# A change to a kernel

A Trainium2 kernel in raw Bass. Each change is traced through the code before it is run; then its result is given, and at the end why.

## The inputs

From the reference program:

~~~python
D_MODEL = 1024
BATCH = 1
SEQ = 1024
DEPTH = 1
CHUNK = 64
Q_BLOCK = 128
A_HEADS = 8
A_HEAD_DIM = 64
A_WIDTH = A_HEADS * A_HEAD_DIM
B_HEADS = 8
B_Q_RANK = 256
B_KV_RANK = 128
B_NOPE = 64
B_ROPE = 32
B_V_DIM = 64
B_WIDTH = B_HEADS * B_V_DIM
ROPE_BASE = 10000.0
FFN_HIDDEN = 2816
NORM_EPS = 1e-6
NEG_INF = -1e30
IN_SIZES = (A_WIDTH, A_WIDTH, A_WIDTH, A_HEADS, B_Q_RANK, B_KV_RANK, B_ROPE, D_MODEL, D_MODEL)
IN_WIDTH = 3 * A_WIDTH + A_HEADS + B_Q_RANK + B_KV_RANK + B_ROPE + 2 * D_MODEL
DEPTH_2 = 2
N_A_LAYERS = (DEPTH_2 + 1) // 2
N_B_LAYERS = DEPTH_2 // 2
DEEPNORM_ALPHA = (2.0 * DEPTH_2) ** 0.25
DEEPNORM_BETA = (8.0 * DEPTH_2) ** -0.25
LN_EPS = 1e-5
RMS_EPS = 1e-5
GLA_HEADS = 4
GLA_DK_TOTAL = D_MODEL // 2
GLA_DV_TOTAL = D_MODEL
GLA_DK = GLA_DK_TOTAL // GLA_HEADS
GLA_DV = GLA_DV_TOTAL // GLA_HEADS
GLA_GATE_RANK = 16
GLA_GATE_TAU = 16.0
GLA_CHUNK = 64
GLA_IN = 2 * GLA_DK_TOTAL + 2 * GLA_DV_TOTAL + GLA_GATE_RANK
SWA_HEAD_DIM = 128
def setup_inputs(seed=0):
    out = dict(first_inputs(seed))
    for name, value in second_inputs(seed + 1).items():
        if name != "x":
            out[name + "_2"] = value
    return out
def setup_inputs(seed=0):
    import zlib
    import numpy as np
    out = dict(_drawn_inputs(seed))
    spreads = {}
    factors = {'norm_mix_g': 2.966,
     'q_a_norm_g': 8.0,
     'kv_a_norm_g': 8.0,
     'b_gate': 8.0,
     'gla_b_a2_2': 6.138,
     'gla_norm_g_2': 27.221,
     'norm_ffn_g': 3.665}
    for name, (base, spread) in spreads.items():
        noise = np.random.default_rng([zlib.crc32(name.encode()), seed]).standard_normal(out[name].shape)
        drawn = base * np.exp(spread * noise) if base else spread * noise
        out[name] = __import__('jax').numpy.asarray(drawn.astype(out[name].dtype))
    for name, factor in factors.items():
        out[name] = (out[name] * factor).astype(out[name].dtype)
    return out
~~~

## The kernel

This version passes the check below. Parts that the changes do not touch are left out, as marked.

~~~python
from contextlib import ExitStack, contextmanager
import numpy as np
import concourse.bass as bass
from concourse import mybir
ALU = mybir.AluOpType
ACT = mybir.ActivationFunctionType
F32 = mybir.dt.float32
F32R = mybir.dt.float32r
BF16 = mybir.dt.bfloat16
I32 = mybir.dt.int32
AX = mybir.AxisListType.X
P = 128
T = 1024
TT = T // P
D = 1024
DC = D // P
HALF = 512
JOB = 1024
# ... lines 19 to 25 left out
FFN_GROUPS = (8, 8, 6)
# ... lines 27 to 32 left out
for _n, _w in VEC_SIZES:
    VEC[_n] = (sum(w for _, w in VEC.values()), _w)
NVEC = sum(w for _, w in VEC.values())
# ... lines 36 to 39 left out
J_MIX = J_LQ + 8
J_WO = J_MIX + 24
J_FFN = J_WO + 8
J_ALR = J_FFN + sum(2 * g + 8 for g in FFN_GROUPS)
J_GLA = J_ALR + 1
J_GG = J_GLA + 16
J_GO = J_GG + 8
J_SWA = J_GO + 8
J_SG = J_SWA + 36
J_SO = J_SG + 8
NJOBS = J_SO + 8
SWA_DIL = (1, 4, 8)
# ... lines 52 to 75 left out
def slot(j):
    return j % 2
def strided_tokens(x, d, m):
    if d == 1:
        return x[:, :, m * P:(m + 1) * P]
    per = T // d
    v = x.rearrange("p c (i r) -> p c r i", r=d)
    return v[:, :, m * P // per, m * P % per:m * P % per + P]
def permuted(x, d):
# ... lines 85 to 91 stand in the diff
            return nc.alloc_sbuf_tensor_at(name, shape, dt, offset=int(base + kb * 1024)).ap()
        size = 207 * 1024
        arena = ctx.enter_context(nc.sbuf_tensor("arena", [P, size // 4], F32))
        base = 16512
        sems = {}
        def S(name):
            if name not in sems:
                sems[name] = ctx.enter_context(nc.semaphore(name))
            return sems[name]
        ps = ctx.enter_context(nc.psum_tensor("ps", [P, 8, HALF], F32))
        def banks(b, n=2):
            return ps[:, b:b + n, :].rearrange("p a b -> p (a b)")
        wh = [sb_at(f"wh{s}", [P, JOB], 4 * s, F32R) for s in range(2)]
        wl = [sb_at(f"wl{s}", [P, JOB], 8 + 4 * s, F32R) for s in range(2)]
# ... lines 106 to 122 left out
        Z = 108.25
# ... lines 124 to 132 left out
        va = sb_at("va", [P, TT, 512], Z + 36)
        ya = sb_at("ya", [P, TT, 512], Z + 52)
# ... lines 135 to 137 left out
        pt = [sb_at(f"pt{s}", [P, TT, P], Z + 84 + 4 * s) for s in range(2)]
# ... lines 139 to 142 left out
        yb = sb_at("yb", [P, TT, 512], Z + 68)
        vb = sb_at("vb", [P, TT, P], Z + 92)
# ... lines 145 to 149 left out
        mh = sb_at("mh", [P, DC, T], 24, F32R)
        ml = sb_at("ml", [P, DC, T], 56, F32R)
        h = sb_at("h", [P, DC, T], Z)
        fh = sb_at("fh", [P, DC, T], Z + 32, F32R)
        fl = sb_at("fl", [P, DC, T], Z + 64, F32R)
        hidh = sb_at("hidh", [P, DC, T], 24, F32R)
        hidl = sb_at("hidl", [P, DC, T], 56, F32R)
# ... lines 157 to 162 left out
        gv = sb_at("gv", [P, TT, 256], 66)
# ... lines 164 to 168 left out
        ogh = sb_at("ogh", [P, DC, T], 24, F32R)
        ogl = sb_at("ogl", [P, DC, T], 56, F32R)
        u = sb_at("u", [P, DC, T], Z)
        x3h = sb_at("x3h", [P, DC, T], 24, F32R)
        x3l = sb_at("x3l", [P, DC, T], 56, F32R)
# ... lines 174 to 178 left out
        wv = sb_at("wv", [P, TT, P], Z + 92)
# ... lines 180 to 184 left out
        sgh = sb_at("sgh", [P, DC, T], Z + 32, F32R)
        sgl = sb_at("sgl", [P, DC, T], Z + 64, F32R)
# ... lines 187 to 191 left out
        cq_c = cols[:, 104:168].rearrange("p (t h) -> p t h", t=TT)
# ... lines 193 to 202 left out
        def _(sp):
            def load(j, s):
                sp.dma_start(stage[s], wpack[j]).then_inc(S(f"w_staged{s}"), 16)
            load(0, 0)
            load(1, 1)
            with sp.Fori(1, NJOBS // 2) as i:
                for s in range(2):
                    sp.wait_ge(S("w_ready"), 2 * i + s - 1)
                    sp.dma_start(stage[s], wpack[bass.ds(2 * i + s, 1)].rearrange("a p n -> (a p) n"))\
                      .then_inc(S(f"w_staged{s}"), 16)
            if NJOBS % 2:
                sp.wait_ge(S("w_ready"), NJOBS - 2)
                load(NJOBS - 1, 0)
        @block.gpsimd
        def _(pool):
            def split(j, s, rounds, first=False):
                pool.wait_ge(S(f"w_staged{s}"), 16 * (rounds + 1))
                if not first:
                    pool.wait_ge(S("job_done"), j - 1)
                pool.sem_inc(S("go_pool"), 1)
                pool.tensor_copy(wh[s], stage[s]).then_inc(S("w_hi"), 1)
                pool.wait_ge(S("w_hi"), j + 1)
                pool.tensor_tensor(wl[s], stage[s], wh[s].bitcast(F32), ALU.subtract).then_inc(S("w_ready"), 1)
# ... lines 226 to 230 left out
            if NJOBS % 2:
                split(NJOBS - 1, 0, NJOBS // 2)
        @block.tensor
# ... lines 234 to 242 stand in the diff
                    for q in range(2):
                        t = slice(q * HALF, (q + 1) * HALF)
                        pe.matmul(ps[0:m, b + q, :], wh[s][:, w], hi[:, k, t], start=k == 0, stop=False)
                        pe.matmul(ps[0:m, b + q, :], wh[s][:, w], lo[:, k, t], start=False, stop=False)
# ... lines 247 to 253 stand in the diff
                for k in range(nk):
                    a, b = pairs(k)
                    xa, xb = (hi[:, k], lo[:, k]) if toks is None else (hi[:, k, toks], lo[:, k, toks])
                    pe.matmul(dst, xa, a, start=k == 0, stop=False)
                    pe.matmul(dst, xa, b, start=False, stop=False)
                    last = pe.matmul(dst, xb, a, start=False, stop=k == nk - 1)
                return last
            def column_sums(need, bank=7, c0=0, src=None):
                src = acc if src is None else src
                pe.wait_ge(*need)
                for t in range(TT):
# ... lines 265 to 273 left out
            for g in range(2):
                pe.wait_ge(S("w_ready"), 2 * g + 2)
                for t in range(TT):
                    n = g * TT + t
                    if n >= 4:
                        pe.wait_ge(S("va_free"), n - 3)
                    last = token_mm(ps[:, n % 4, 0:256], xh, xl,
                                    lambda k: (wh[k // 4][:, (k % 4) * 256:(k % 4) * 256 + 256],
                                               wl[k // 4][:, (k % 4) * 256:(k % 4) * 256 + 256]),
                                    8, slice(t * P, (t + 1) * P))
                    last.then_inc(S("va_full"), 1)
                pe.wait_ge(S("va_full"), g * TT + TT)
                pe.sem_inc(S("job_done"), 2)
                if g == 0:
                    spread((S("diag"), 1), 4, ta)
            for c in range(4):
                if c < 2:
                    pe.wait_ge(S("va_free"), 2 * TT)
                else:
                    pe.wait_ge(S("lat_free"), c - 1)
                gemm(J_LAT + c, slot(J_LAT + c), 2 * (c % 2), xh, xl)
            column_sums((S("cq_ss"), 1), 7, 0, tb)
            column_sums((S("ckv_ss"), 1), 6, 0, acc)
            spread((S("diag"), 2), 4, ta)
            spread((S("diag"), 3), 6, tb)
            pe.wait_ge(S("c_ready"), 1)
# ... lines 300 to 305 stand in the diff
                    a, t = STEPS[s]
                    q, k, mask = heads(a)
                    if s >= 2:
# ... lines 309 to 345 left out
            with pe.Fori(0, 4) as c:
# ... lines 347 to 349 left out
                for n in range(2):
                    gemm(J_QK + 2 * c + n, n, 2 * n, xh, xl)
                pe.wait_ge(S("a_qkread"), 2 * c + 2)
# ... lines 353 to 358 stand in the diff
                pe.wait_ge(S("b_yread"), 16 * c)
                pe.wait_ge(S("b_p"), 16 * c)
                gemm(J_LQ + 2 * c, 0, 0, cqh, cql, nk=2, use=False).then_inc(S("b_q0"), 1)
                gemm(J_LQ + 2 * c, 0, 2, cqh, cql, nk=2, w0=256)
                gemm(J_LQ + 2 * c + 1, 1, 4, cqh[:, 2:3, :], cql[:, 2:3, :], nk=1, use=False).then_inc(S("b_k"), 1)
                for t in range(TT):
                    last = token_mm(ps[:, 6 + t // 4, (t % 4) * P:(t % 4 + 1) * P], cqh[:, 2:3, :], cql[:, 2:3, :],
                                    lambda k: (wh[1][:, P:2 * P], wl[1][:, P:2 * P]), 1, slice(t * P, (t + 1) * P))
                last.then_inc(S("job_done"), 1)
                pe.wait_ge(S("b_gread"), 2 * c + 2)
# ... lines 369 to 374 stand in the diff
                if n >= 4:
                    pe.wait_ge(S("yt_read"), n - 3)
                for t in range(4):
                    last = pe.transpose(ps[:, n % 4, t * P:(t + 1) * P], y[:, 4 * q + t, c * P:(c + 1) * P], ident)
                last.then_inc(S("yt"), 1)
            with pe.Fori(0, 4) as i:
                for u in range(2):
# ... lines 382 to 384 left out
                    pe.wait_ge(S("mix_free"), 4 * i + 2 * u)
                    gemm(j, (3 * u) % 2, 0, xh, xl)
                    gemm(j + 1, (3 * u + 1) % 2, 2, xh, xl)
# ... lines 388 to 412 stand in the diff
                    gate_up(i)
# ... lines 414 to 427 stand in the diff
            pe.wait_ge(S("c_a2"), 16)
            for a in range(4):
                if a >= 2:
# ... lines 431 to 435 left out
            s0 = slot(J_GLA)
            with pe.Fori(0, 4) as i:
                pe.wait_ge(S("gla_b"), 4)
                pe.wait_ge(S("g_norm"), 2 * i)
                gemm(J_GLA + 4 * i, s0, 0, fh, fl)
                gemm(J_GLA + 4 * i + 1, 1 - s0, 2, fh, fl)
                pe.wait_ge(S("w_ready"), J_GLA + 4 * i + 4)
                for t in range(TT):
                    last = token_mm(ps[:, 4 + t // 2, (t % 2) * 256:(t % 2 + 1) * 256], fh, fl,
                                    lambda k: tuple(w[(s0, 1 - s0)[k // 4]][:, (k % 4) * 256:(k % 4) * 256 + 256]
                                                    for w in (wh, wl)), 8, slice(t * P, (t + 1) * P))
# ... lines 447 to 449 left out
                pe.sem_inc(S("job_done"), 2)
# ... lines 451 to 490 left out
                        last.then_inc(S("g_o"), 1)
                column_sums((S("g_ss"), i + 1))
                spread((S("diag"), i + 6), 4, ge1)
# ... lines 494 to 535 stand in the diff
                        s = 32 * gi + x
                        k0, nb, mask = swa_keys(d, m)
                        if s >= 4:
                            pe.wait_ge(S("w_oread"), 96 * j + s - 3)
                        dst = ps[:, 4 + s % 4, 0:nb * P]
                        pe.matmul(dst, wq[hd % 2][:, m * P:(m + 1) * P], wk[:, k0:k0 + nb * P], start=True, stop=False)
                        pe.matmul(dst, identb, mask, start=False, stop=True).then_inc(S("w_s"), 1)
                    def tr(x):
                        hd, m = steps[x]
# ... lines 545 to 551 left out
                    def pv(x):
                        hd, m = steps[x]
# ... lines 554 to 560 left out
                    pe.wait_ge(S("w_e"), 15 * j + E0 + 1)
                    swa_gemm(6 * gi + 2, 0)
                    pe.wait_ge(S("wv_read"), 6 * j + 2 * gi + 2)
                    swa_gemm(6 * gi + 3, 2)
                    for x in range(-3, 32):
                        if 0 <= x + 1 < 32:
                            tr(x + 1)
                        if x + 3 < 32:
                            hd, m = steps[x + 3]
# ... lines 570 to 578 stand in the diff
                    for m in range(TT):
                        last = pe.transpose(ps[0:4, 2 * gi + m // 4, (m % 4) * P:(m % 4 + 1) * P],
                                            cols[:, 32 * gi + m:32 * gi + m + 25:8], ident)
                    last.then_inc(S("w_lt"), 1)
                pe.wait_ge(S("w_wt"), j + 1)
                for n in range(12):
                    hd, gi = n // 3, n % 3
                    if n >= 4:
                        pe.wait_ge(S("w_used"), 12 * j + n - 3)
                    for q in range(2):
                        last = pe.matmul(ps[:, 2 * (n % 4) + q, :], ident[0:4, hd:hd + 1].broadcast_to([4, P]),
                                         lt[:, gi, q * HALF:(q + 1) * HALF], start=True, stop=True)
# ... lines 591 to 604 stand in the diff
            ch = Tally(S("act_chain"))
            act.dma_start(vec_sb, vecs).then_inc(S("c_vec"), 16)
            act.dma_start(ident, consts[:, 0:P]).then_inc(S("c_in"), 16)
            act.dma_start(keep01, consts[:, 6 * P:7 * P]).then_inc(S("c_in"), 16)
            act.dma_start(tb[:, 0:5 * P], consts[:, P:6 * P]).then_inc(S("c_in"), 16)
            act.dma_start(krope[64:128, :].bitcast(I32), pos).then_inc(S("c_pos"), 16)
            for c in range(DC):
                act.dma_start(xin[:, c, :], xT[c * P:(c + 1) * P, :]).then_inc(S(f"x_in{c // 2}"), 16)
# ... lines 613 to 626 left out
            for n in range(2 * TT):
                g, t = n // TT, n % TT
# ... lines 629 to 631 left out
                if n == TT - 1:
# ... lines 633 to 646 left out
            act.activation(az, az, ACT.Ln, bias=1.0).then_inc(S("fl"), 1)
            act.wait_ge(S("c_ready"), 1)
            act.dma_start(cscr, krope[0:8, :]).then_inc(S("c_out"), 16)
            for c in range(3):
                act.wait_ge(S("cqx"), c + 1)
# ... lines 652 to 657 stand in the diff
                        kw = (STEPS[s][1] + 1) * P
                        t = (ta, tb)[s % 2]
                        act.wait_ge(S(tag + "_m"), 16 * c + s + 1)
                        if s >= 2:
# ... lines 662 to 681 left out
            with act.Fori(0, 4) as c:
                act.wait_ge(S("c_out"), 16)
                act.wait_ge(S("cqh"), 3)
                act.wait_ge(S("cqn"), 3)
                act.wait_ge(S("a_m"), 16 * c)
                for a in range(2):
# ... lines 688 to 693 stand in the diff
                act.activation(kb[a][64:96, :], krope[64:96, :], ACT.Copy).then_inc(S("kb_rope"), 1)
            with act.Fori(0, 4) as c:
                for a in range(2):
                    act.wait_ge(*((S("job_done"), 2 * c + J_LQ + 1) if a else (S("b_q0"), c + 1)))
                    act.activation(qb[a][0:64, :], ps[0:64, 2 * a:2 * a + 2, :].rearrange("p a b -> p (a b)"), ACT.Copy)
                act.wait_ge(S("b_k"), c + 1)
                for a in range(2):
                    act.activation(kb[a][0:64, :], ps[64 * a:64 * a + 64, 4:6, :].rearrange("p a b -> p (a b)"), ACT.Copy)
# ... lines 702 to 707 stand in the diff
                if n == 0:
                    act.wait_ge(S("b_yread"), 64)
                if n == 8:
                    act.wait_ge(S("yt"), 8)
                act.activation(hi[:, c, q * HALF:(q + 1) * HALF], ps[:, n % 4, :], ACT.Copy).then_inc(S("yth"), 1)
            with act.Fori(0, 8) as i:
                for n, (t, name) in enumerate(((ta, "bg_a"), (tb, "bg_b"))):
# ... lines 715 to 720 stand in the diff
            for c in range(DC):
                act.activation(mh[:, c, :], merged[:, c, :], ACT.Copy).then_inc(S("m_hi"), 1)
            for c in range(DC):
                act.wait_ge(S("h_new"), c + 1)
                if c:
                    act.wait_ge(S("ffn_ss"), c)
                act.activation(fh[:, c, :], h[:, c, :], ACT.Copy, scale=vec("g_ffn", c)).then_inc(S("f_hi"), 1)
# ... lines 728 to 730 left out
            n_g = 0
            for gi, g in enumerate(FFN_GROUPS):
                with act.Fori(0, g) as i:
                    n = i + n_g
                    act.wait_ge(S("gu_g"), n + 1)
# ... lines 736 to 738 left out
                    act.activation(hidh[:, bass.ds(i, 1), :].rearrange("p a b -> p (a b)"), acc, ACT.Copy)\
                       .then_inc(S("hid_hi"), 1)
                n_g += g
            for c in range(DC):
                act.wait_ge(S("d_read"), 16 + c + 1)
                if c:
# ... lines 745 to 750 stand in the diff
            for a in range(4):
                act.wait_ge(S("gz_abs"), a + 1)
                ch.link(act, act.activation(ge1, ge1, ACT.Exp))
                act.activation(ge1, ge1, ACT.Ln, bias=1.0).then_inc(S("gz_ln"), 1)
            with looped(act, 4, ch, 0) as i:
# ... lines 756 to 760 left out
                for t in range(TT):
# ... lines 762 to 787 left out
            with act.Fori(0, 8) as i:
                act.wait_ge(S("gg_g"), i + 1)
# ... lines 790 to 792 left out
                act.activation(ogh[:, bass.ds(i, 1), :].rearrange("p a b -> p (a b)"), acc, ACT.Copy)\
                   .then_inc(S("gg_hi"), 1)
            def layer_norm(l, dst):
# ... lines 796 to 799 left out
                    act.activation((ta, tb)[c % 2], u[:, c, :], ACT.Square).then_inc(S("ln_sq"), 1)
                for c in range(DC):
                    act.wait_ge(S("ln_t"), 8 * l + c + 1)
# ... lines 803 to 808 stand in the diff
            act.dma_start(sin2, rope2[:, T:2 * T]).then_inc(S("c_rope2"), 16)
            with act.Fori(0, 2) as j:
                for gi, d in enumerate(SWA_DIL):
# ... lines 812 to 814 left out
                    for q in range(2):
                        act.wait_ge(*((S("job_done"), J_SWA + 18 * j + 6 * gi + 2) if q else
                                      (S("wv_half"), 3 * j + gi + 1)))
                        act.activation(wv[:, 4 * q:4 * q + 4, :].rearrange("p a b -> p (a b)"), ps[:, 2 + q, :],
                                       ACT.Copy).then_inc(S("wv_read"), 1)
                    for x in range(34):
                        s = 32 * gi + x
                        if x < 32:
                            nb = swa_keys(d, x % TT)[1]
# ... lines 824 to 829 left out
                        if 1 <= x <= 32:
                            r = s - 1
                            nb = swa_keys(d, (x - 1) % TT)[1]
# ... lines 833 to 837 left out
                        if x >= 2:
                            r = s - 2
                            act.wait_ge(S("w_o"), 96 * j + r + 1)
                            hd, m = (x - 2) // TT, (x - 2) % TT
                            dst = strided_tokens(og[:, 4 * gi + hd:4 * gi + hd + 1, :], d, m)[:, 0]
# ... lines 843 to 845 left out
                for gi, d in enumerate(SWA_DIL):
# ... lines 847 to 859 left out
            with act.Fori(0, 4) as i:
                for n in range(2):
                    act.wait_ge(S("job_done"), J_SG + 2 * i + n + 1)
                    act.wait_ge(S("sg_m"), 2 * i + n)
# ... lines 864 to 866 left out
                    act.activation(sgh[:, bass.ds(2 * i + n, 1), :].rearrange("p a b -> p (a b)"), acc, ACT.Copy)\
# ... lines 868 to 874 left out
        def _(dve):
# ... lines 876 to 888 left out
            def diagonal(dst, col, sig):
                TTn(dst.rearrange("p (t q) -> p t q", t=TT), ident.unsqueeze(1).broadcast_to([P, TT, P]),
                    col.unsqueeze(2).broadcast_to([P, TT, P]), ALU.mult).then_inc(sig, 1)
# ... lines 892 to 901 left out
            rsqrt_cols((S("col_sums"), 1), ps[:, 7, 0:TT], TT, 1.0 / D, EPS, rc)
# ... lines 903 to 923 left out
            for c in range(3):
                dve.wait_ge(S("job_done"), J_LAT + c + 1)
# ... lines 926 to 931 left out
            rsqrt_cols((S("col_sums"), 2), ps[:, 7, 0:TT], TT, 1.0 / 256, EPS, y_c[:, 8:16])
            diagonal(ta, y_c[:, 8:16], S("diag"))
            rsqrt_cols((S("col_sums"), 3), ps[:, 6, 0:TT], TT, 1.0 / P, EPS, y_c[:, 16:24])
            dve.wait_ge(S("col_sums"), 2)
            diagonal(tb, y_c[:, 16:24], S("diag"))
            dve.wait_ge(S("job_done"), J_LAT + 4)
# ... lines 938 to 949 left out
            for c in range(3):
# ... lines 951 to 954 left out
                if c == 1:
                    dve.wait_ge(S("fl"), 1)
                    L(STT(z, z, 0.0, az, ALU.min, ALU.subtract))
                    dve.tensor_tensor_scan(cT, ones[0:8, 0:1].broadcast_to([8, T]), z, 0.0, ALU.mult, ALU.add)\
                       .then_inc(S("c_ready"), 1)
            for c in range(3):
# ... lines 961 to 966 stand in the diff
                        kw = (STEPS[s][1] + 1) * P
                        t = (ta, tb)[s % 2]
                        dve.wait_ge(S(tag + "_s"), 16 * c + s + 1)
# ... lines 970 to 979 left out
            with looped(dve, 4, ch, 32) as c:
                dve.wait_ge(S("job_done"), 2 * c + J_QK + 1)
                STT(qs, banks(0), 0.125, rs, ALU.mult, ALU.mult).then_inc(S("a_qkread"), 1)
                dve.wait_ge(S("job_done"), 2 * c + J_QK + 2)
                TTn(ks, banks(2), rs, ALU.mult).then_inc(S("a_qkread"), 1)
                dve.wait_ge(S("nc_in"), 32 * c + 32)
                def scores(s, kw, t, sc):
                    if s >= 2:
                        dve.wait_ge(S("a_pt"), GROUPS * c + FIRST_GROUP[s - 1])
                    a, m = STEPS[s]
                    cqcol = cq_c[:, m, bass.ds(2 * c + a, 1)]
# ... lines 991 to 996 stand in the diff
                    q = ps[:, 2 * a:2 * a + 2, :]
                    ro, sw = slice(64, 96), slice(96, 128)
                    TTn(ta[ro, :], q[sw].rearrange("p a b -> p (a b)"), sin1[sw, :], ALU.mult)
# ... lines 1000 to 1002 left out
                dve.wait_ge(S("kb_rope"), 2)
                def scores(s, kw, t, sc):
                    mx = t_c[:, s % 2:s % 2 + 1]
# ... lines 1006 to 1011 stand in the diff
                dve.wait_ge(S("yth"), n + 1)
                TTn(lo[:, c, t], ps[:, n % 4, :], hi[:, c, t].bitcast(F32), ALU.subtract).then_inc(S("yt_read"), 1)
            dve.wait_ge(S("yt_read"), 16)
            with looped(dve, 8, ch, 2) as i:
                dve.wait_ge(S("mix_done"), i)
                for n, t in enumerate((ta, tb)):
                    dve.wait_ge(S("job_done"), 3 * i + J_MIX + n + 1)
                    TTn(t, banks(2 * n), rs, ALU.mult).then_inc(S("mix_free"), 1)
                dve.wait_ge(S("job_done"), 3 * i + J_MIX + 3)
                for n, t in enumerate((ta, tb)):
# ... lines 1022 to 1027 stand in the diff
            L(dve.memset(acc, 0.0))
            for c in range(DC):
                dve.wait_ge(S(f"x_in{c // 2}"), 64)
                dve.wait_ge(S("job_done"), J_WO + c + 1)
                TTn(h[:, c, :], h[:, c, :], banks(2 * (c % 2)), ALU.add).then_inc(S("h_new"), 1)
                dve.wait_ge(S("h_new"), c + 1)
                dve.wait_ge(S("f_hi"), c + 1)
                STT(fl[:, c, :], h[:, c, :], vec("g_ffn", c), fh[:, c, :].bitcast(F32), ALU.mult, ALU.subtract)
                dve.wait_ge(S("h_sq"), c + 1)
                TTn(acc, acc, ta, ALU.add).then_inc(S("ffn_ss"), 1)
                dve.wait_ge(S("ffn_ss"), c + 1)
            rsqrt_cols((S("col_sums"), 4), ps[:, 7, 0:TT], TT, 1.0 / D, EPS, rc)
            diagonal(tb, rc, S("diag"))
            dve.wait_ge(S("rs_ready"), 2)
            j0, n_g, n_d = J_FFN, 0, 0
            for gi, g in enumerate(FFN_GROUPS):
                with looped(dve, g, ch, 1) as i:
                    n = i + n_g
                    dve.wait_ge(S("hid_ready"), n)
                    dve.wait_ge(S("job_done"), 2 * i + j0 + 1)
                    TTn(ta, banks(0), rs, ALU.mult).then_inc(S("gu_g"), 1)
                    dve.wait_ge(S("job_done"), 2 * i + j0 + 2)
                    TTn(acc, banks(2), rs, ALU.mult).then_inc(S("gu_u"), 1)
# ... lines 1051 to 1054 left out
                    TTn(hidl[:, bass.ds(i, 1), :].rearrange("p a b -> p (a b)"), acc,
                        hidh[:, bass.ds(i, 1), :].rearrange("p a b -> p (a b)").bitcast(F32), ALU.subtract)\
                        .then_inc(S("hid_ready"), 1)
                n_g += g
                j0 += 2 * g
                if gi < len(FFN_GROUPS) - 1:
                    with dve.Fori(0, 4) as i:
                        for n in range(2):
                            hc = h[:, bass.ds(2 * i + n, 1), :].rearrange("p a b -> p (a b)")
                            dve.wait_ge(S("job_done"), 2 * i + n + j0 + 1)
                            TTn(hc, hc, banks(2 * n), ALU.add).then_inc(S("d_read"), 1)
                    dve.wait_ge(S("d_read"), 8 * (gi + 1))
                j0 += 8
            j0 -= 8
            dve.wait_ge(S("hid_ready"), n_g)
            L(dve.memset(acc, 0.0))
            for c in range(DC):
                dve.wait_ge(S("job_done"), j0 + c + 1)
                TTn(h[:, c, :], h[:, c, :], banks(2 * (c % 2)), ALU.add).then_inc(S("d_read"), 1)
                dve.wait_ge(S("d_read"), 16 + c + 1)
                dve.wait_ge(S("f2_hi"), c + 1)
                STT(fl[:, c, :], h[:, c, :], vec("g_fin", c), fh[:, c, :].bitcast(F32), ALU.mult, ALU.subtract)
# ... lines 1077 to 1082 stand in the diff
            dve.wait_ge(S("job_done"), J_ALR + 1)
            TTn(ta[0:16, :], banks(0)[0:16, :], rs[0:16, :], ALU.mult).then_inc(S("alr"), 1)
            L(dve.memset(resets, 1.0))
            L(dve.memset(resets[:, 0:T:P], 0.0))
# ... lines 1087 to 1100 left out
            def decay_keys(t):
                at = t * P
                for lo, n, w in ((0, 4, 64), (4, 4, P)):
                    ref = gb[:, at + 16 * lo + 7:at + 16 * (lo + n):16].unsqueeze(2).broadcast_to([P, n, w])
                    yield by(gkr[t % 2][:, 0:256] if lo == 0 else gkr[t % 2][:, 256:768], w), ref, \
                        [x[:, at:at + w].unsqueeze(1).broadcast_to([P, n, w]) for x in (gb, gk)]
            with looped(dve, 4, ch, 16) as i:
                dve.wait_ge(S("g_norm"), 2 * i)
                dve.wait_ge(S("job_done"), 4 * i + J_GLA + 1)
# ... lines 1110 to 1116 left out
                TTn(by(ge1, P), by(gb, P)[:, :, P - 1:P].broadcast_to([P, TT, P]), by(gb, P), ALU.subtract)\
# ... lines 1118 to 1120 left out
                dve.wait_ge(S("job_done"), 4 * i + J_GLA + 2)
# ... lines 1122 to 1158 left out
                rsqrt_cols((S("col_sums"), i + 6), ps[:, 7, 0:TT], TT, 1.0 / 256, RMS_EPS, y_c[:, 8:16])
# ... lines 1160 to 1165 left out
            with looped(dve, 4, ch, 2) as i:
                for n in range(2):
                    dve.wait_ge(S("gg_done"), 2 * i + n)
                    dve.wait_ge(S("job_done"), 2 * i + J_GG + n + 1)
                    TTn(ta, banks(2 * n), rs, ALU.mult).then_inc(S("gg_g"), 1)
# ... lines 1171 to 1175 left out
                    TTn(ogl[:, bass.ds(2 * i + n, 1), :].rearrange("p a b -> p (a b)"), acc,
                        ogh[:, bass.ds(2 * i + n, 1), :].rearrange("p a b -> p (a b)").bitcast(F32),
                        ALU.subtract).then_inc(S("gg_done"), 1)
            def residual(l, xa, xb, factor, j0):
                L(dve.memset(acc, 0.0))
                for c in range(DC):
                    t = (ta, tb)[c % 2]
                    L(TTn(t, xa[:, c, :].bitcast(F32), xb[:, c, :].bitcast(F32), ALU.add))
                    if factor is not None:
                        L(TTn(t, t, factor, ALU.mult))
                    dve.wait_ge(S("job_done"), j0 + c + 1)
                    STT(u[:, c, :], t, ALPHA, banks(2 * (c % 2)), ALU.mult, ALU.add).then_inc(S("u_new"), 1)
                    dve.wait_ge(S("u_new"), 8 * l + c + 1)
                    TTn(acc, acc, u[:, c, :], ALU.add).then_inc(S("u_ss"), 1)
                    dve.wait_ge(S("u_ss"), 8 * l + c + 1)
            def layer_norm(l, lo):
                mean = t_c[:, 8:16]
                dve.wait_ge(S("col_sums"), 10 + 2 * l)
                L(TS(mean, ps[:, 7, 0:TT], 1.0 / D, None, ALU.mult))
# ... lines 1195 to 1204 left out
                rsqrt_cols((S("col_sums"), 11 + 2 * l), ps[:, 7, 0:TT], TT, 1.0 / D, LN_EPS, mean)
                diagonal(ta, mean, S("diag"))
                dve.wait_ge(S("spread"), 11 + 2 * l)
                for c in range(DC):
                    t = (ta, tb)[c % 2]
                    if c >= 2:
                        dve.wait_ge(S("ln_lo" if lo is not None else "ln_out"), 8 * l + c - 1)
                    STT(t, u[:, c, :], vec(f"ln_g{l}", c), banks(4), ALU.mult, ALU.mult).then_inc(S("ln_t"), 1)
                    if lo is not None:
                        dve.wait_ge(S("ln_t"), 8 * l + c + 1)
                        dve.wait_ge(S("ln_out"), 8 * l + c + 1)
                        STT(lo[:, c, :], t, vec(f"ln_b{l}", c), x3h[:, c, :].bitcast(F32), ALU.add, ALU.subtract)\
                            .then_inc(S("ln_lo"), 1)
# ... lines 1218 to 1223 stand in the diff
                elif n == 1:
                    L(TTn(acc[64:128, :], banks(b)[0:64, :], sin2[0:64, :], ALU.mult))
                elif n == 2:
                    L(TTn(banks(b), banks(b), cos2, ALU.mult))
                else:
                    TTn(permuted(dst, d), in_token_order(banks(b), d), in_token_order(acc, d), ALU.add)\
                        .then_inc(S("w_e"), 1)
            dve.wait_ge(S("c_rope2"), 32)
            with looped(dve, 2, ch, SWA_CH) as j:
                dve.wait_ge(S("so_done"), 4 * j)
                for gi, d in enumerate(SWA_DIL):
                    if gi:
                        dve.wait_ge(S("w_e"), 15 * j + 5 * gi)
                        dve.wait_ge(S("w_pn"), 96 * j + 32 * gi)
                    for n in range(2):
                        if n:
                            dve.wait_ge(S("w_e"), 15 * j + 5 * gi + 1)
                        dve.wait_ge(S("job_done"), 18 * j + J_SWA + 6 * gi + (3 if n else 1))
                        for part in range(4):
                            rope_part(part, 0, wq[0] if n else wk, d)
                    for x in range(32):
                        s = 32 * gi + x
                        hd, m = x // TT, x % TT
# ... lines 1247 to 1252 left out
                        if hd < 3 and 2 <= m < 6:
                            if m == 2:
                                dve.wait_ge(S("w_e"), 15 * j + 5 * gi + 2 + hd)
                                dve.wait_ge(S("job_done"), 18 * j + J_SWA + 6 * gi + 4 + hd)
                            rope_part(m - 2, 2 * ((hd + 1) % 2), wq[(hd + 1) % 2], d)
# ... lines 1258 to 1274 left out
                for hd in range(4):
                    for gi in range(3):
                        n = 3 * hd + gi
                        dve.wait_ge(S("w_bc"), 12 * j + n + 1)
                        oc = og[:, 4 * gi + hd, :]
                        TTn(oc, oc, banks(2 * (n % 4)), ALU.mult).then_inc(S("w_used"), 1)
                        if gi:
                            dve.wait_ge(S("w_used"), 12 * j + n + 1)
                            if gi == 1:
                                L(TTn(oc, oc, og[:, hd, :], ALU.add))
                            else:
                                TTn(so[:, bass.ds(4 * j + hd, 1), :].rearrange("p a b -> p (a b)"), oc,
                                    og[:, 4 + hd, :], ALU.add).then_inc(S("so_done"), 1)
            dve.wait_ge(S("so_done"), 8)
            with dve.Fori(0, 4) as i:
                for n in range(2):
                    dve.wait_ge(S("sg_done"), 2 * i + n)
                    dve.wait_ge(S("sg_s"), 2 * i + n + 1)
                    TTn(ta, ta, banks(2 * n), ALU.mult).then_inc(S("sg_m"), 1)
                    dve.wait_ge(S("sg_m"), 2 * i + n + 1)
# ... lines 1295 to 1297 left out
                    TTn(sgl[:, bass.ds(2 * i + n, 1), :].rearrange("p a b -> p (a b)"), acc,
                        sgh[:, bass.ds(2 * i + n, 1), :].rearrange("p a b -> p (a b)").bitcast(F32),
                        ALU.subtract).then_inc(S("sg_done"), 1)
            dve.wait_ge(S("sg_done"), 8)
            residual(1, x3h, x3l, None, J_SO)
# ... lines 1303 to 1309 left out
def pack(i):
# ... lines 1311 to 1314 left out
    def column_jobs(w, lo, n):
        for c in range(n):
            jobs.append(padded(chunks(w[:, lo + c * P:lo + (c + 1) * P])))
# ... lines 1318 to 1393 left out
                          axis=1).astype(np.float32)
def rope_tables():
    inv = (ROPE_BASE ** (-(np.arange(64) * 2.0) / P)).astype(np.float32)
# ... lines 1397 to 1402 stand in the diff
    nc = bacc.Bacc("TRN2", target_bir_lowering=False, num_devices=1)
    arrays = {
        "wpack": pack(i),
        "xT": np.ascontiguousarray(np.asarray(i["x"])[0].T),
        "pos": np.ascontiguousarray(np.broadcast_to(np.asarray(i["positions"]), (64, T))),
        "vecs": pack_vectors(i),
        "w_a2": np.ascontiguousarray(np.asarray(i["gla_w_a2_2"])[0]),
        "consts": constants(),
        "rope2": rope_tables(),
    }
# ... lines 1413 to 1418 stand in the diff
~~~

## The check

Each version is built for the chip and then run in the instruction-level simulator with its race detector on. The run must end, and the outputs must be finite and agree with the reference within bounds. A version can fail by a data race, a semaphore race, a deadlock, NaN or inf, wrong values, a read of memory that it has not written, or a refusal by the build. The simulator fills memory that was never written with NaN and refuses most reads of bytes that still belong to an earlier tile. The race detector takes semaphore waits and drains, with what follows from them, as order. Queue order serves between TensorE's matmuls and transposes, except in the row-tile case below; on another engine it does not order a compute instruction's write after an earlier compute instruction's read, whatever the distance. It also counts as data races, when nothing orders them, two engines on one PSUM bank and 32-partition quadrant, reads included; two matmuls from different row tiles of one tiling mode into one bank and quadrant; and two Pool instructions in which different Q7 cores both read or both write the same 16 partitions, the cores being counted from each operand's start partition. A wait on an engine's compute instruction covers its earlier compute instructions. Most reads of SBUF or PSUM bytes last written under another tensor's name are refused, padding included.

## Change 1, to the kernel above

~~~diff
--- before.py
+++ after.py
@@ -85,7 +85,7 @@
     return x if d == 1 else x.rearrange("p (r i) -> p i r", r=d)
 def in_token_order(x, d):
     return x if d == 1 else x.rearrange("p (i r) -> p i r", r=d)
-def program(nc, wpack, xT, pos, vecs, w_a2, consts, rope2, cscr, out):
+def program(nc, wpack, xT, pos, vecs, w_a2, consts, rope2, cscr, out, stop=99):
     ctx = ExitStack()
     with ctx:
         def sb_at(name, shape, kb, dt=F32):
@@ -234,9 +234,10 @@
         def _(pe):
             def rows_of(b, n=2):
                 return [ps[:, b + q, :] for q in range(n)]
-            def gemm(j, s, b, hi, lo, nk=8, w0=0, m=P, use=True, ready=None):
-                pe.wait_ge(S("w_ready"), j + 1)
-                for k in range(nk):
+            def gemm(j, s, b, hi, lo, nk=8, w0=0, m=P, use=True, ready=None, part=None):
+                if part is None or part[0] == 0:
+                    pe.wait_ge(S("w_ready"), j + 1)
+                for k in part or range(nk):
                     if ready:
                         ready(k)
                     w = slice(w0 + k * P, w0 + k * P + m)
@@ -247,7 +248,7 @@
                     for q in range(2):
                         t = slice(q * HALF, (q + 1) * HALF)
                         last = pe.matmul(ps[0:m, b + q, :], wl[s][:, w], hi[:, k, t], start=False, stop=k == nk - 1)
-                if use:
+                if use and k == nk - 1:
                     last.then_inc(S("job_done"), 1)
                 return last
             def token_mm(dst, hi, lo, pairs, nk, toks):
@@ -300,6 +301,8 @@
             for t in range(TT):
                 last = pe.transpose(ps[:, 0, t * 8:t * 8 + 8], krope[0:8, t * P:(t + 1) * P], ident[0:8, 0:8])
             last.then_inc(S("cT"), 1)
+            if stop <= 1:
+                return
             def attend(tag, sread, c, heads, v_of):
                 G0 = GROUPS * c
                 def qk(s):
@@ -353,6 +356,8 @@
                 pe.wait_ge(S("a_yread"), 16 * c)
                 attend("a", "a_m", c, lambda a: (qs[64 * a:64 * a + 64, :], ks[64 * a:64 * a + 64, :], causal_mask),
                        lambda a, kb_: va[:, kb_, bass.ds((2 * c + a) * 64, 64)])
+            if stop <= 2:
+                return
             with pe.Fori(0, 4) as c:
                 pe.wait_ge(S("a_yread"), 64)
                 pe.wait_ge(S("cqn"), 3)
@@ -369,6 +374,8 @@
                 pe.wait_ge(S("b_gread2"), c + 1)
                 attend("b", "b_p", c, lambda a: (qb[a][0:96, :], kb[a][0:96, :], chunk_mask),
                        lambda a, kb_: vb[:, kb_, 64 * a:64 * a + 64])
+            if stop <= 3:
+                return
             pe.wait_ge(S("b_yread"), 64)
             for n in range(16):
                 y, c, q = (ya, yb)[n // 8], (n % 8) // 2, n % 2
@@ -388,25 +395,24 @@
                     pe.wait_ge(S("mix_done"), 2 * i + u)
                     gemm(j + 2, (3 * u + 2) % 2, 4, yah, yal, nk=4, use=False)
                     gemm(j + 2, (3 * u + 2) % 2, 6, ybh, ybl, nk=4, w0=512)
+            if stop <= 4:
+                return
             with pe.Fori(0, 4) as i:
                 for u in range(2):
-                    pe.wait_ge(S("m_split"), 8)
-                    pe.wait_ge(S("mix_done"), 8)
-                    if u == 0:
-                        pe.wait_ge(S("h_new"), 2 * i)
-                    gemm(J_WO + 2 * i + u, u, 2 * u, mh, ml)
+                    gemm(J_WO + 2 * i + u, u, 2 * u, mh, ml,
+                         ready=None if u else lambda k: pe.wait_ge(S("m_split"), k + 1))
+                    pe.wait_ge(S("h_new"), 2 * i + u)
             j0, n_g, n_d = J_FFN, 0, 0
             for gi, g in enumerate(FFN_GROUPS):
-                def gate_up(i):
+                def gate_up(i, ready=None):
                     pe.wait_ge(S("gu_g"), i + n_g)
-                    gemm(j0 + 2 * i, 0, 0, fh, fl)
+                    gemm(j0 + 2 * i, 0, 0, fh, fl, ready=ready)
                     pe.wait_ge(S("gu_u"), i + n_g)
                     gemm(j0 + 2 * i + 1, 1, 2, fh, fl)
                 pe.wait_ge(S("h_new"), 8)
-                pe.wait_ge(S("ffn_ss"), 8)
                 pe.wait_ge(S("d_read"), n_d)
                 if gi == 0:
-                    gate_up(0)
+                    gate_up(0, lambda k: pe.wait_ge(S("ffn_ss"), k + 1))
                     column_sums((S("ffn_ss"), 8))
                     spread((S("diag"), 4), 4, tb)
                 with pe.Fori(1 if gi == 0 else 0, g) as i:
@@ -414,14 +420,16 @@
                 n_g += g
                 j0 += 2 * g
                 with pe.Fori(0, 4) as i:
-                    pe.wait_ge(S("hid_ready"), n_g)
-                    pe.wait_ge(S("d_read"), i * 2 + n_d)
                     for u in range(2):
-                        gemm(j0 + 2 * i + u, u, 2 * u, hidh, hidl, nk=g)
+                        gemm(j0 + 2 * i + u, u, 2 * u, hidh, hidl, nk=g,
+                             ready=None if u else lambda k: pe.wait_ge(S("hid_ready"), n_g - g + k + 1))
+                        pe.wait_ge(S("d_read"), 2 * i + u + n_d)
                 n_d += 8
                 j0 += 8
-            pe.wait_ge(S("x2_ss"), 8)
-            gemm(J_ALR, slot(J_ALR), 0, fh, fl)
+            if stop <= 5:
+                return
+            pe.wait_ge(S("d_read"), 24)
+            gemm(J_ALR, slot(J_ALR), 0, fh, fl, ready=lambda k: pe.wait_ge(S("x2_ss"), k + 1))
             column_sums((S("x2_ss"), 8))
             spread((S("diag"), 5), 4, tb)
             pe.wait_ge(S("alr"), 1)
@@ -494,42 +502,45 @@
             pe.wait_ge(S("g_norm"), 8)
             with pe.Fori(0, 4) as i:
                 for n in range(2):
-                    pe.wait_ge(S("gg_g"), 2 * i)
                     gemm(J_GG + 2 * i + n, slot(J_GG + n), 2 * n, fh, fl)
+                    pe.wait_ge(S("gg_g"), 2 * i + n)
+            pe.wait_ge(S("gg_g"), 8)
             with pe.Fori(0, 4) as i:
-                pe.wait_ge(S("gg_done"), 8)
-                pe.wait_ge(S("u_new"), 2 * i)
                 for n in range(2):
-                    gemm(J_GO + 2 * i + n, slot(J_GO + n), 2 * n, ogh, ogl)
+                    gemm(J_GO + 2 * i + n, slot(J_GO + n), 2 * n, ogh, ogl,
+                         ready=None if n else lambda k: pe.wait_ge(S("gg_done"), k + 1))
+                    pe.wait_ge(S("u_new"), 2 * i + n)
             def layer_norm(l, summed):
                 column_sums(summed)
                 spread((S("diag"), 10 + 2 * l), 4, ta)
                 column_sums((S("ln_ss"), 8 * l + 8))
                 spread((S("diag"), 11 + 2 * l), 4, ta)
             layer_norm(0, (S("u_ss"), 8))
-            pe.wait_ge(S("ln_lo"), 8)
+            if stop <= 6:
+                return
             with pe.Fori(0, 2) as j:
                 pe.wait_ge(S("so_done"), 4 * j)
                 J0 = J_SWA + 18 * j
-                def swa_gemm(n, b):
-                    gemm(J0 + n, slot(J_SWA + n), b, x3h, x3l)
+                def swa_gemm(n, b, part=None, ready=None):
+                    return gemm(J0 + n, slot(J_SWA + n), b, x3h, x3l, part=part, ready=ready)
+                def values(gi, m):
+                    n = 6 * gi + 1
+                    sv = slot(J_SWA + n)
+                    if m == 0:
+                        pe.wait_ge(S("w_ready"), J0 + n + 1)
+                    last = token_mm(ps[:, 2 + m // 4, (m % 4) * P:(m % 4 + 1) * P],
+                                    strided_tokens(x3h, SWA_DIL[gi], m), strided_tokens(x3l, SWA_DIL[gi], m),
+                                    lambda k: (wh[sv][:, k * P:(k + 1) * P], wl[sv][:, k * P:(k + 1) * P]),
+                                    8, None)
+                    if m == 3:
+                        last.then_inc(S("wv_half"), 1)
+                    if m == TT - 1:
+                        last.then_inc(S("job_done"), 1)
+                swa_gemm(0, 0, ready=lambda k: pe.wait_ge(S("ln_lo"), k + 1))
+                for m in range(TT):
+                    values(0, m)
                 for gi, d in enumerate(SWA_DIL):
                     E0 = 5 * gi
-                    if gi:
-                        pe.wait_ge(S("w_e"), 15 * j + E0 - 1)
-                    swa_gemm(6 * gi, 0)
-                    if gi:
-                        pe.wait_ge(S("w_e"), 15 * j + E0)
-                    pe.wait_ge(S("w_ready"), J0 + 6 * gi + 2)
-                    sv = slot(J_SWA + 6 * gi + 1)
-                    for m in range(TT):
-                        last = token_mm(ps[:, 2 + m // 4, (m % 4) * P:(m % 4 + 1) * P],
-                                        strided_tokens(x3h, d, m), strided_tokens(x3l, d, m),
-                                        lambda k: (wh[sv][:, k * P:(k + 1) * P], wl[sv][:, k * P:(k + 1) * P]),
-                                        8, None)
-                        if m == 3:
-                            last.then_inc(S("wv_half"), 1)
-                    last.then_inc(S("job_done"), 1)
                     steps = [(hd, m) for hd in range(4) for m in range(TT)]
                     def qk(x):
                         hd, m = steps[x]
@@ -570,9 +581,16 @@
                             if m == 0:
                                 pe.wait_ge(S("w_e"), 15 * j + E0 + 2 + hd)
                             qk(x + 3)
-                            if m == TT - 1 and hd < 2:
-                                swa_gemm(6 * gi + 4 + hd, 2 * hd)
                         if x >= 0:
+                            hd, m = steps[x]
+                            if m == 0 and (hd < 2 or gi < 2):
+                                pe.wait_ge(S("w_e"), 15 * j + E0 + 2 + hd)
+                            if hd < 2:
+                                swa_gemm(6 * gi + 4 + hd, 2 * hd, part=range(m, m + 1))
+                            elif gi < 2 and hd == 2:
+                                swa_gemm(6 * gi + 6, 0, part=range(m, m + 1))
+                            elif gi < 2:
+                                values(gi + 1, m)
                             pv(x)
                 pe.wait_ge(S("w_lse"), j + 1)
                 for gi in range(3):
@@ -591,14 +609,15 @@
                     last.then_inc(S("w_bc"), 1)
             pe.wait_ge(S("so_done"), 8)
             with pe.Fori(0, 4) as i:
-                pe.wait_ge(S("sg_done"), 2 * i)
                 for n in range(2):
                     gemm(J_SG + 2 * i + n, slot(J_SG + n), 2 * n, x3h, x3l)
+                    pe.wait_ge(S("sg_m"), 2 * i + n)
+            pe.wait_ge(S("sg_m"), 8)
             with pe.Fori(0, 4) as i:
-                pe.wait_ge(S("sg_done"), 8)
-                pe.wait_ge(S("u_new"), 2 * i + 8)
                 for n in range(2):
-                    gemm(J_SO + 2 * i + n, slot(J_SO + n), 2 * n, sgh, sgl)
+                    gemm(J_SO + 2 * i + n, slot(J_SO + n), 2 * n, sgh, sgl,
+                         ready=None if n else lambda k: pe.wait_ge(S("sg_done"), k + 1))
+                    pe.wait_ge(S("u_new"), 2 * i + n + 8)
             layer_norm(1, (S("u_ss"), 16))
         @block.scalar
         def _(act):
@@ -652,6 +671,8 @@
                 act.activation(cqh[:, c, :], cqf[:, c, :], ACT.Copy).then_inc(S("cqh"), 1)
             act.wait_ge(S("cT"), 1)
             act.activation(cq_c.rearrange("p t h -> p (t h)"), ps[:, 0, 0:64], ACT.Copy).then_inc(S("cT_read"), 1)
+            if stop <= 1:
+                return
             def attend(tag, c, biased):
                 for s in range(17):
                     if s < 16:
@@ -688,6 +709,8 @@
                     act.dma_start(nc_b[:, a, :], cscr[bass.ds(2 * c + a, 1), :].broadcast_to([P, T]))\
                        .then_inc(S("nc_in"), 16)
                 attend("a", c, True)
+            if stop <= 2:
+                return
             act.wait_ge(S("kr"), 1)
             act.wait_ge(S("a_yread"), 64)
             for a in range(2):
@@ -702,6 +725,8 @@
                 act.wait_ge(S("job_done"), 2 * c + J_LQ + 2)
                 act.activation(vb[:, :, :].rearrange("p a b -> p (a b)"), banks(6), ACT.Copy).then_inc(S("b_gread2"), 1)
                 attend("b", c, False)
+            if stop <= 3:
+                return
             for n in range(16):
                 hi, c, q = (yah, ybh)[n // 8], (n % 8) // 2, n % 2
                 act.wait_ge(S("yt"), n + 1)
@@ -715,6 +740,8 @@
                     act.wait_ge(S("mix_free"), 2 * i + n + 1)
                     act.sem_inc(S("go_act"), 1)
                     act.activation(t, t, ACT.Sigmoid, bias=vec_dyn(name, i)).then_inc(S("mix_s"), 1)
+            if stop <= 4:
+                return
             act.wait_ge(S("mix_done"), 8)
             for c in range(DC):
                 act.dma_start(h[:, c, :], xT[c * P:(c + 1) * P, :]).then_inc(S(f"x_in{c // 2}"), 16)
@@ -745,6 +772,8 @@
                     act.wait_ge(S("x2_ss"), c)
                 act.activation(fh[:, c, :], h[:, c, :], ACT.Copy, scale=vec("g_fin", c)).then_inc(S("f2_hi"), 1)
                 act.activation(ta, h[:, c, :], ACT.Square).then_inc(S("h2_sq"), 1)
+            if stop <= 5:
+                return
             act.dma_start(wa2, w_a2).then_inc(S("c_a2"), 16)
             act.wait_ge(S("spread"), 5)
             act.activation(rs, banks(4), ACT.Copy).then_inc(S("rs_ready"), 1)
@@ -803,6 +832,8 @@
                     act.activation(dst[:, c, :], (ta, tb)[c % 2], ACT.Identity, bias=vec(f"ln_b{l}", c))\
                        .then_inc(S("ln_out"), 1)
             layer_norm(0, x3h)
+            if stop <= 6:
+                return
             act.wait_ge(S("ln_lo"), 8)
             act.wait_ge(S("ln_out"), 8)
             act.dma_start(cos2, rope2[:, 0:T]).then_inc(S("c_rope2"), 16)
@@ -961,6 +992,8 @@
                 dve.wait_ge(S("cqh"), c + 1)
                 TTn(cql[:, c, :], cqf[:, c, :], cqh[:, c, :].bitcast(F32), ALU.subtract).then_inc(S("cqn"), 1)
             dve.wait_ge(S("cqn"), 3)
+            if stop <= 1:
+                return
             def attend(tag, c, y, col, scores):
                 for s in range(18):
                     if s < 16:
@@ -991,6 +1024,8 @@
                     L(STT(t[:, 0:kw], nc_b[:, a, 0:kw], cqcol, sc, ALU.subtract, ALU.subtract))
                     dve.tensor_reduce(mn_c[:, s % 4:s % 4 + 1], t[:, 0:kw], AX, ALU.min).then_inc(S("a_m"), 1)
                 attend("a", c, ya, c * P, scores)
+            if stop <= 2:
+                return
             with looped(dve, 4, ch, 36) as c:
                 for a in range(2):
                     dve.wait_ge(*((S("job_done"), 2 * c + J_LQ + 1) if a else (S("b_q0"), c + 1)))
@@ -1006,6 +1041,8 @@
                     L(dve.tensor_reduce(mx, sc, AX, ALU.max))
                     TS(mn_c[:, s % 4:s % 4 + 1], mx, -(96.0 ** -0.5), None, ALU.mult).then_inc(S("b_m"), 1)
                 attend("b", c, yb, c * P, scores)
+            if stop <= 3:
+                return
             for n in range(16):
                 hi, lo, c, q = (yah, ybh)[n // 8], (yal, ybl)[n // 8], (n % 8) // 2, n % 2
                 t = slice(q * HALF, (q + 1) * HALF)
@@ -1022,6 +1059,8 @@
                     dve.wait_ge(S("mix_s"), 2 * i + n + 1)
                     L(TTn(t, t, banks(4 + 2 * n), ALU.mult))
                 TTn(merged[:, bass.ds(i, 1), :].rearrange("p a b -> p (a b)"), ta, tb, ALU.add).then_inc(S("mix_done"), 1)
+            if stop <= 4:
+                return
             for c in range(DC):
                 dve.wait_ge(S("m_hi"), c + 1)
                 TTn(ml[:, c, :], merged[:, c, :], mh[:, c, :].bitcast(F32), ALU.subtract).then_inc(S("m_split"), 1)
@@ -1077,6 +1116,8 @@
                 dve.wait_ge(S("h2_sq"), c + 1)
                 TTn(acc, acc, ta, ALU.add).then_inc(S("x2_ss"), 1)
                 dve.wait_ge(S("x2_ss"), c + 1)
+            if stop <= 5:
+                return
             rsqrt_cols((S("col_sums"), 5), ps[:, 7, 0:TT], TT, 1.0 / D, EPS, rc)
             diagonal(tb, rc, S("diag"))
             dve.wait_ge(S("rs_ready"), 3)
@@ -1218,6 +1259,8 @@
             dve.wait_ge(S("gg_done"), 8)
             residual(0, fh, fl, rs, J_GO)
             layer_norm(0, x3l)
+            if stop <= 6:
+                return
             def rope_part(n, b, dst, d):
                 if n == 0:
                     L(TTn(acc[0:64, :], banks(b)[64:128, :], sin2[64:128, :], ALU.mult))
@@ -1397,6 +1440,7 @@
     ang = (np.arange(T, dtype=np.float32)[None, :] * inv[:, None]).astype(np.float32)
     cos, sin = np.cos(ang), np.sin(ang)
     return np.concatenate([np.tile(cos, (2, 1)), np.concatenate([sin, -sin])], axis=1).astype(np.float32)
+STOP = 99
 def kernel(**i):
     import concourse.bacc as bacc
     from concourse.bass_utils import run_bass_kernel_spmd
@@ -1413,6 +1457,6 @@
     aps = [nc.dram_tensor(n, a.shape, mybir.dt.from_np(a.dtype), kind="ExternalInput").ap() for n, a in arrays.items()]
     cscr = nc.dram_tensor("cscr", (8, T), F32, kind="Internal").ap()
     out = nc.dram_tensor("outT", (D, T), F32, kind="ExternalOutput").ap()
-    program(nc, *aps, cscr, out)
+    program(nc, *aps, cscr, out, stop=STOP)
     r = run_bass_kernel_spmd(nc, [arrays], core_ids=[0])
     return np.ascontiguousarray(r.results[0]["outT"].T)[None]
~~~

### Trace

1. Hunks in order.
- `program(..., stop=99)`, the `if stop <= n: return` lines, `STOP = 99`: early exits at 1 to 6.
- `gemm`: new `part`; `w_ready` wait only for a part starting at 0; `job_done` only at `k == nk - 1`.
- WO: banks 0-3, `m_split` per k, `h_new` wait moved after each gemm.
- FFN gate/up: `ffn_ss` per k in the first gate. Down: banks 0-3, `hid_ready` per k, `d_read` wait moved behind each gemm.
- ALR: `d_read` 24, then `x2_ss` per k.
- GG/GO: banks 0-3, `gg_g`, `gg_done`, `u_new`.
- SWA: `ln_lo` per k; gemms and `values` interleaved with `pv(x)`, banks 0-3, `w_e`.
- SG/SO: `sg_m`, `sg_done`, `u_new`.

2. Stops. Every test compares 99 with at most 6, so no return is taken. The full program is built and the stubs have no effect.

3. `gemm` with parts. `part or range(nk)` with `range(0, 1)` is truthy, since its length is 1. Eight calls with k = 0..7 give start at 0, stop at 7, one `w_ready` wait and one `job_done`. The weight slot stays held, because `job_done` rises only after k = 7.

4. WO. Gemm n = 2i+u writes banks 2u and 2u+1. Is tile n-2 read before it? The wait behind gemm n-1 asks `h_new` >= n-1, which is tiles 0..n-2. For n = 2 that is 1, so tile 0 is read; for n = 7 it is 6, so tile 5 is read. For n = 0 the earlier users are the mix reads on DVE; `m_split` >= 1 comes from a DVE instruction behind all of them. `mh` chunk k is ordered too, because DVE waits `m_hi` c+1 before raising `m_split`. At u = 1, i = 0 the preceding gemm already asked for `m_split` 8.

5. First gate. `h_new` 8 is still waited, so banks 0-3 are free. Chunk k of `fh`/`fl` is needed: DVE waits `f_hi` c+1, writes `fl`, then raises `ffn_ss` to c+1. The per-k wait covers both halves.

6. Down projection, group 0, g = 8. After the gate loop, `n_g` = 8 and `j0` = J_FFN+16. Gemm (i=0, u=0) waits `w_ready` j0+1, then `ready(0)`: `hid_ready` >= 8-8+0+1 = 1. It then issues `pe.matmul(ps[0:m, 0, :], ..., start=True)` into bank 0, then bank 1.
Who last read banks 0 and 1? The gate of i = 7: `TTn(ta, banks(0), rs, ALU.mult).then_inc(S("gu_g"), 1)`, raising `gu_g` from 7 to 8. What has PE waited for? `gate_up(7)` asked `gu_g` >= 7 and `gu_u` >= 7, both about iteration 6. Nothing between it and this gemm asks for `gu_g` 8. The moved `pe.wait_ge(S("d_read"), 2 * i + u + n_d)` stands behind the gemm and asks 0 here. The old block asked `hid_ready` 8 before the first matmul, which covered the read.

7. Could the order come indirectly? `w_ready` for job j comes from Pool, whose visible waits are `w_staged`, `job_done` >= j-1 and `w_hi`. For j = J_FFN+16 that is J_FFN+15: the gate job of i = 7 is done on PE. It says nothing of DVE's read, which itself starts only on that `job_done`. The SP load waits only on `w_ready`. DVE also waits `hid_ready` >= 7 before this read, so a slow sigmoid path on ACT can delay it while PE goes on. Pool's lines 226-230 are left out, but they belong to the same `split` calls. No order exists in the printed code. Different k waits reach `hid_ready` 8 only at k = 7, after bank 0 has been overwritten and accumulated.
The PSUM page makes this a bank-by-quadrant conflict between a TensorE write and a VectorE read.

8. The other banks there. Gemm (0, 1) writes banks 2-3, read by `TTn(acc, banks(2), ...)`. It follows `hid_ready` 8 from k = 7 of the first gemm, so it is covered. Later down gemms have `d_read` >= n-1, as in step 4. The fault in banks 0-1 recurs in groups 1 (`n_g` = 16, first wait 9) and 2 (`n_g` = 22, first wait 17).

9. ALR. `d_read` 24 frees the banks of the last down tiles, and `x2_ss` k+1 follows the `fl` write of chunk k. This place is ordered.

10. GG/GO. Behind gemm n comes `gg_g` >= n, counting reads of tiles 0..n-1, stronger than needed. `gg_g` 8 is asked before GO, so bank 0 is free there; `gg_done` k+1 covers `ogh` and `ogl`. That explicit wait is precisely what the FFN place has no counterpart for.

11. SWA. K goes to bank 0, q0 to bank 0 after `w_e` +1, q1 to bank 2 after `wv_read`. At x = 0, gemm +4 into bank 0 waits `w_e` E0+2 (q0 roped); x = 8, +5 into bank 2 waits E0+3; x = 16, next K waits E0+4; x = 24, `values` in banks 2-3 waits E0+5. Each count matches the last reader. Gemm +4 ends at x = 7, and DVE ropes it from its x = 10, so no cycle appears. At j = 0 `ln_lo` per k covers `x3h` and `x3l`.

12. SG/SO. `sg_m` n behind gemm n, then `sg_m` 8 before SO: the DVE reads are done, and the ACT reads precede them through `sg_s`. `sg_done` k+1 covers the operands.

13. Weighing. One fault is found: the first down gemm of each FFN group writes PSUM banks 0-1 with nothing ordering it after DVE's read of the last gate product. The lack of order holds on every schedule, even where timing would leave the values right. No earlier changed place fails. The forecast is a data race report at the first FFN group.

Verdict before the run: it fails with a data race (chance of passing: 5 in 100).

### Result

The version failed with a data race.

~~~text
PsumBankConflict: PSUM bank conflict (core 0): PE WRITE(ps) and the earlier DVE READ(ps) both use PSUM bank 0, partitions 0-31, and nothing orders them: the earlier instruction is DVE instruction #783 and engine PE is only synchronized with DVE instructions through #779.
Prior Instruction I-10322 : DVE TensorTensor wait:S[job_done]>=R[DVE_tmp_10319] out=[dt.float32@ta_65_set:[[1024, 128], [1, 1024]]] in=[dt.float32@ps_set:[[4096, 128], [1, 1024]], dt.float32@rs_64_set:[[1024, 128], [1, 1024]]] op=AluOpType.mult  update:S[gu_g]++1
Current Instruction I-2646 :  PE Matmult wait:S[hid_ready]>=1 out=[dt.float32@ps_set:[[4096, 128], [1, 512]]] in=[dt.float32r@hidh_98_set:[[8192, 128], [1, 512]], dt.float32r@wh0_49_set:[[1024, 128], [1, 128]]] start_tensor_calc=True stop_tensor_calc=False tile_size=(128, 128) tile_position=(0, 0) 
~~~

## Trying a fix

Step 6 found it: PE's `hid_ready>=1` Matmult is the down gemm's first write to bank 0. DVE #783, the read raising `gu_g`, lies beyond #779, the last that PE knows. A repair must order all three groups' last gate reads before that write.

~~~diff
--- before.py
+++ after.py
@@ -420,4 +420,5 @@
                 n_g += g
                 j0 += 2 * g
+                pe.wait_ge(S("gu_g"), n_g)
                 with pe.Fori(0, 4) as i:
                     for u in range(2):
~~~

`n_g` is already advanced, so PE waits for `gu_g` 8, 16 and 22, the last read of banks 0-1 in each group. DVE needs only issued gate jobs and `hid_ready` up to `n_g - 1`, so no cycle forms. Banks 2-3 follow the full `hid_ready` count, and the per-k waits stay. The remaining risk is a second fault in the unreached GG, SWA or SG stages, whose printed counts hold. Chance of passing: 88 in 100.

The patched version passed the check.

The pass confirms that the `gu_g` waits cure the fault in the simulator; the patched version was not run on a chip. They give up the overlap of the first down matmuls with the last gate read, and keep the per-k `hid_ready` waits. The forecast's "the last read of banks 0-1 in each group" is false: `TTn(hc, hc, banks(2 * n), ALU.add)` reads them later in groups 0 and 1, at n = 0, and the down reads of group 2 do so at even c. The awaited read is the last gate read. No other place to mend shows.

## Why change 1 failed

The deciding rule is in the check and on the Trainium skill's PSUM page: two engines on one bank and quadrant need an order. Before the change, `pe.wait_ge(S("hid_ready"), n_g)` gave it, because DVE raises that count behind its gate read.

A chip could be harmed, by `PSUM_COLLISION` with wrong read data, or by the new product overwriting the gate before it is read (not run).

The trace in hindsight. The forecast was right. Step 6 decided it, with the `gu_g` gap of 7 against 8; step 8's first waits of 9 and 17 recount correctly. One aside is false: step 10 calls `gg_g` >= n "stronger than needed". Gemm n+1 reuses the banks of tile n-1, whose read raises `gg_g` to n, so the wait is exactly what is needed.

Step 7 leaned on left-out Pool lines; the message's "nothing orders them" settles that doubt. Step 11's interleaving rests partly on left-out `pv`, `tr` and DVE lines; the pass of the patched version supports it in the simulator. Step 4's closing of WO stands: `m_split` >= 1 follows all the mix reads on DVE.

To carry over. When one wait for a full count is split into per-chunk waits, list what else the old wait ordered, especially the last reader of the PSUM banks that the first matmul overwrites. A slot-release wait moved behind each gemm does nothing for the first gemm of the loop, so another wait has to cover that one, as `m_split` does at WO and `gg_g` 8 does at GO.
